# A change to a kernel

A Trainium2 kernel in raw Bass. Each change is traced through the code before it is run; then its result is given, and at the end why.

## The inputs

From the reference program:

~~~python
D_MODEL = 1024
BATCH = 1
SEQ = 256
DEPTH = 1
N_HEADS_ATTN = 8
HEAD_DIM = 64
D_ATTN = N_HEADS_ATTN * HEAD_DIM
Q_BLOCK = 128
D_SSM = D_MODEL // 2
SSM_GROUP = 16
N_SSM_GROUPS = D_SSM // SSM_GROUP
SSM_STATE = 64
DT_MIN = 1e-3
DT_MAX = 1e-1
N_EXPERT_GROUPS = 4
EXPERTS_PER_GROUP = 8
N_EXPERTS = N_EXPERT_GROUPS * EXPERTS_PER_GROUP
TOP_K = 2
D_EXPERT = D_MODEL // 4
D_IN_PROJ = 3 * D_ATTN + N_HEADS_ATTN + D_SSM + 2 * D_MODEL
EPS = 1e-6
NEG_INF = -1e30
DEPTH_2 = 2
N_MIXERS = 2
MEM_LEN = 256
MEM_HEADS = 4
MEM_WIDTH = MEM_HEADS * HEAD_DIM
MIX_WIDTH = D_MODEL - MEM_WIDTH
CONV_WIDTH = 31
MOBA_HEADS = MIX_WIDTH // HEAD_DIM
MOBA_BLOCK = 256
MOBA_TOPK = 3
Q_CHUNK = 64
N_GROUPS = 4
EXPERT_TOPK = 2
D_EXPERT_2 = 512
LN_EPS = 1e-5
DEEPNORM_ALPHA = (2 * DEPTH_2) ** 0.25
DEEPNORM_BETA = (8 * DEPTH_2) ** -0.25
N_CONV_LAYERS = (DEPTH_2 + 1) // 2
N_MOBA_LAYERS = DEPTH_2 // 2
_drawn_inputs = setup_inputs
def setup_inputs(seed=0):
    out = dict(first_inputs(seed))
    for name, value in second_inputs(seed + 1).items():
        if name != "x":
            out[name + "_2"] = value
    return out
def setup_inputs(seed=0):
    import zlib
    import numpy as np
    out = dict(_drawn_inputs(seed))
    spreads = {}
    factors = {'norm_mix_g': 3.116,
     'q_norm_g': 8.0,
     'k_norm_g': 5.363,
     'ssm_A_re': 64.0,
     'ssm_B_re': 3.074,
     'ssm_C_re': 2.871,
     'b_router_group': 12.714,
     'b_router_expert': 14.719,
     'conv_dw_b_2': 5.36,
     'conv_ln_g_2': 74.06,
     'conv_ln_b_2': 71.112,
     'b_rg_2': 7.703,
     'b_re_2': 21.683,
     'norm_ffn_g': 3.304}
    for name, (base, spread) in spreads.items():
        noise = np.random.default_rng([zlib.crc32(name.encode()), seed]).standard_normal(out[name].shape)
        drawn = base * np.exp(spread * noise) if base else spread * noise
        out[name] = __import__('jax').numpy.asarray(drawn.astype(out[name].dtype))
    for name, factor in factors.items():
        out[name] = (out[name] * factor).astype(out[name].dtype)
    return out
~~~

## The kernel

This version passes the check below. Parts that the changes do not touch are left out, as marked.

~~~python
from contextlib import ExitStack
import numpy as np
import concourse.bass as bass
from concourse import mybir
ALU = mybir.AluOpType
ACT = mybir.ActivationFunctionType
AX = mybir.AxisListType
F32 = mybir.dt.float32
I32 = mybir.dt.int32
P = 128
D = 1024
KD = D // P
# ... lines 13 to 15 left out
NE, NG, EPG = 32, 4, 8
NR = NG + NE
TOP_K = 2
GROUP = {"e1": 4, "e2": 2, "e3": 2}
CAPS = {e: P // x for e, x in GROUP.items()}
STEPS = {e: NE // x for e, x in GROUP.items()}
# ... lines 22 to 34 left out
MIX = 768
# ... lines 36 to 64 left out
FIRST_LOADS = {"e1": (0, 1, 2, 3, 4, 5, 6, 7, 8, 9, 10, 11), "e2": (3, 4, 5, 0, 2, 1), "e3": (1, 2, 3, 4, 0, 5)}
# ... lines 66 to 69 left out
def _build(ctx, nc, ins, out):
# ... lines 71 to 73 left out
    def flag(name):
        if name not in sems:
            sems[name] = ctx.enter_context(nc.semaphore(name))
        return sems[name]
# ... lines 78 to 81 left out
    x_sb = sb("x_sb", [P, TH, D])
# ... lines 83 to 89 left out
    before = sb("before", [P, P])
# ... lines 91 to 93 left out
    vec = sb("vec", [P, NVEC])
    rows = sb("rows", [P, 2, D])
    head_sel = rows[:, 0, :].rearrange("p (h t) -> p h t", h=8)
# ... lines 97 to 101 left out
    small = sb("small", [P, 256])
# ... lines 103 to 107 left out
    def at(off, *dims):
        n = int(np.prod(dims))
        a = arena[:, off:off + n]
        if len(dims) == 1:
            return a
        names = "abcd"[:len(dims)]
        return a.rearrange(f"p ({' '.join(names)}) -> p {' '.join(names)}",
                           **{c: d for c, d in zip(names[:-1], dims[:-1])})
    V = lambda name: vec[:, VEC[name][0]:VEC[name][1]]
    gates = at(0, 16, T)
    h_tok = at(0, TH, D)
# ... lines 119 to 134 left out
    P_buf = rows[:, :, :].rearrange("p a (b t) -> p (a b) t", b=4)
# ... lines 136 to 153 left out
    xh = at(0, TH, D)
    S = at(2048, 2, TH, P)
# ... lines 156 to 164 left out
    og = at(6400, D)
# ... lines 166 to 172 left out
    junk = at(12288, D)
    w_memk = xT
    w_memv = at(10880, KD, 256)
    gain = rows[:, 0, :]
    mem_tok = at(9216, TH, D)
# ... lines 178 to 183 left out
    rms_ms = small[:, 0:2]
    rms_r = small[:, 2:4]
    half_ms = small[:, 6:10]
    table_junk = small[:, 13:14]
    ln_r = small[:, 4:6]
    ln_off = small[:, 10:12]
    nmax, psums, precip = (small[:, 156 + 8 * n:164 + 8 * n] for n in range(3))
    def buffers(name):
        if name == "at1":
            return NBUF1, lambda n: 2 * (NBUF - NBUF1 + n % NBUF1)
        return NBUF, lambda n: 2 * (n % NBUF)
    Ft = small[:, 16:32].rearrange("p (a h) -> p a h", a=2)
# ... lines 196 to 201 stand in the diff
    s_ang = ssm_s[:, 4:6, :].rearrange("p c j -> p (c j)")
    mix_tmp = at(7168, 2, T)
    square_junk = at(14336, D)
    qk_sq = at(13312, TH, 1024)
    tiles = {"e1": (S, Sw, SwT, xg, sg, hT),
             "e2": (at(12288, 1, TH, P), at(12800, 2, TH, P), at(13312, T), at(4096, 2, KD, P), at(13568, 512), at(14080, 4, P))}
    tiles["e3"] = tiles["e2"]
# ... lines 209 to 223 left out
    psum = ctx.enter_context(nc.psum_tensor("psum", [P, 8, 512], F32))
# ... lines 225 to 252 left out
        for th in range(TH):
            use2(w, th)
    use2("f")
    for th in range(TH):
        use2("v", th)
    for w in ("qT", "kT"):
        for th in range(TH):
# ... lines 260 to 274 left out
    def plan_moe(name):
        for n in range(4):
            use((name + "xT", n), (4, 5, 2, 3)[n] if name == "e3" else 2 + n)
# ... lines 278 to 292 left out
    use2("mean")
# ... lines 294 to 300 left out
    for th in range(TH):
# ... lines 302 to 307 left out
    for th in range(TH):
# ... lines 309 to 312 left out
    plan_moe("e3")
    before_moe["e3"] = list(uses)
# ... lines 315 to 345 left out
    for part, (names, width) in enumerate(zip(STREAM, (3, NSLOT, NSLOT))):
        for n, c in enumerate(names):
# ... lines 348 to 363 left out
    def load_chunk(sp, c):
        s, _, prior = where[c]
        if isinstance(prior, str):
            full(sp, *last_use[prior])
        else:
            for half in range(2):
                if prior[half]:
                    sp.wait_ge(used[2 * s + half], prior[half] + SEED)
        sp.dma_start(ring[:, s, :], ins["stream"][CHUNKS.index(c)]).then_inc(loaded[2 * s], 16)
# ... lines 373 to 380 left out
    def moe_view(e, hs):
        if hs == ROWS_SLOT:
            return rows[:, :, :].rearrange("p r d -> p (r d)")
# ... lines 384 to 388 left out
        return ring[:, hs // 2, (hs % 2) * 2048:(hs % 2 + 1) * 2048]
    def moe_steps(e):
        return [e + n for n in ("_sel", "_gd", "_d21", "_split") + (() if e == "e1" else ("_rest0", "_rest1", "_parts")) + ("_items",) + (("_tap_col",) if e == "e1" else ())]
    def normed(ln, e):
        return [ln + "_var0", e + "_tok0", ln + "_var1", e + "_tok1a", e + "_tok"]
    milestones = {
        "vec": ["x_ms0", "h_tok0", "x_ms1", "h_tok1", "ssm_adt", "ssm_angle", "ssm_powers2", "ssm_state0",
# ... lines 396 to 405 stand in the diff
    def finish(eng, who, name):
        assert milestones[who][said[who]] == name, (name, milestones[who][said[who]])
        said[who] += 1
        eng.sem_inc(finished[who], 1)
# ... lines 410 to 416 stand in the diff
    SEED = 1
    def moe_wait(eng, e, name, value):
        eng.wait_ge(flag("moe_" + name), value + (before_layer(e, name) + SEED))
    heads_before = {"at1": 0, "at2": 8, "at3m": 12, "at3": 16}
    def attn_wait(eng, name, what, value):
        per_unit = 1 if what == "logits" else 2
        eng.wait_ge(flag("attn_" + what), per_unit * (value + heads_before[name]))
# ... lines 424 to 431 left out
    def _(sp):
        for th in range(TH):
            sp.dma_start(x_sb[:, th, :], ins["x"][th * P:(th + 1) * P, :]).then_inc(flag(f"x_loaded{th}"), 16)
        sp.dma_start(vec[:, :], ins["vec"]).then_inc(flag("vec_loaded"), 16)
        first = ins["stream"][CHUNKS.index("u")]
        sp.dma_start(ring[:, where["u"][0], 0:SLOT // 2], first[:, 0:SLOT // 2]).then_inc(flag("u_first_rows"), 16)
        sp.dma_start(ring[:, where["u"][0], SLOT // 2:SLOT], first[:, SLOT // 2:SLOT]).then_inc(loaded[2 * where["u"][0]], 16)
        for jj in range(4):
            r = slice(32 * jj, 32 * jj + 32)
            for c_ in range(2):
                own = ins["b_blk"][c_].rearrange("p (q j) s -> p q j s", q=NQ)[r, :, jj, :]
                sp.dma_start(b_rows[r, c_, :, :], own).then_inc(flag("b_loaded"), 16)
        sp.dma_start(wf[:, :, :], ins["wf"]).then_inc(small_sem, 16)
        sp.dma_start(brow[:, :], ins["brow"].partition_broadcast(P)).then_inc(small_sem, 16)
        sp.dma_start(wr[:, :, :], ins["wr"][0]).then_inc(flag("router_w"), 16)
        for c in STREAM[0][1:]:
            load_chunk(sp, c)
        for part, e in enumerate(("e1", "e2", "e3")):
            if part == 0:
                full(sp, "y", NQ - 1)
            base = moe_used[e]
            X = GROUP[e]
            last = STEPS[e] // 2 - 1
            def load_group(u, step, i, more=True):
                slots = moe_slots(e, u)
                if e == "e1":
                    for w, (hs, per, at_u) in enumerate(slots):
                        if w:
                            sp.wait_ge(used[hs], i * per + (base[hs] + at_u + SEED))
                            load_expert(w, hs, step)
                    if more:
                        hs = moe_slots(e, 1 - u)[0][0]
                        sp.wait_ge(used[hs], i + (base[hs] + u + SEED))
                        load_expert(0, hs, step + 1)
                    return
                for part_ in range(3):
                    for half in range(2):
                        for w in (2 * part_, 2 * part_ + 1):
                            if w:
                                hs, per, at_u = slots[w]
                                sp.wait_ge(used[hs + half], i * per + (base[hs + half] + at_u + SEED))
                                load_half(w, hs + half, step, half)
                if more:
                    hs = moe_slots(e, 1 - u)[0][0]
                    for half in range(2):
                        sp.wait_ge(used[hs + half], i + (base[hs + half] + u + SEED))
                        load_half(0, hs + half, step + 1, half)
            def load_half(w, hs, step, half):
                expert = step * X + w % X
                src = ins[e + ("_gate", "_up", "_down")[w // X]][expert, :, half * 2048:(half + 1) * 2048]
                sp.dma_start(half_view(hs), src).then_inc(loaded[hs], 16)
            def load_expert(w, hs, step):
                expert = step * X + w % X
                sp.dma_start(moe_view(e, hs), ins[e + ("_gate", "_up", "_down")[w // X]][expert, :, :]).then_inc(loaded[hs], 16)
            for w in FIRST_LOADS[e]:
                hs = moe_slots(e, 0)[w][0]
                if moe_after[e][hs // 2]:
                    full(sp, *last_use[moe_after[e][hs // 2]])
# ... lines 490 to 497 left out
            else:
                after(sp, "vec", "e1_tok")
                load_expert(0, ROWS_SLOT, 1)
            with sp.Fori(0, last) as i:
                load_group(1, i * 2 + 1, i)
                load_group(0, i * 2 + 2, i + 1)
            load_group(1, STEPS[e] - 1, last, more=False)
            after(sp, "vec", e + "_items")
            n = sp.value_load(ovf[0:1, 2 * NOVF:2 * NOVF + 1], min_val=0, max_val=ITEMS[e] // X)
            with sp.If(n > 0):
                with sp.Fori(0, n) as k:
                    for w, (hs, per, _) in enumerate(moe_slots(e, 0)):
                        expert = sp.value_load(ovf[0:1, bass.ds(k * X + (NOVF + w % X), 1)], min_val=0, max_val=NE - 1)
                        for hs_ in (hs,) if e == "e1" else (hs, hs + 1):
                            sp.wait_ge(used[hs_], moe_used[e][hs_] + STEPS[e] // 2 * per + SEED)
                        sp.wait_ge(flag(e + "_ovf_pe"), k * OVF_PE + (2, 2, 4)[w // X])
                        sp.dma_start(moe_view(e, hs), ins[e + ("_gate", "_up", "_down")[w // X]][expert, :, :]).then_inc(
                            flag(e + f"_ovf_loaded{w // X}"), 16)
                sp.wait_ge(flag("moe_sum_ready"), int(e[1]))
# ... lines 517 to 526 stand in the diff
        n = [0]
        def step(ins_):
            n[0] += 1
            ins_.then_inc(made, 1)
            po.wait_ge(made, n[0])
        step(po.memset(ident[:, :], 0.0))
        step(po.affine_select(out=ident[:, :], in_=ident[:, :], compare_op=ALU.not_equal, fill=1.0, base=0,
                              pattern=[[-1, P]], channel_multiplier=1))
        finish(po, "pool", "ident")
        step(po.memset(rows[:, 0, :], 1.0))
# ... lines 537 to 541 left out
        finish(po, "pool", "c_zeros")
# ... lines 543 to 549 left out
        step(po.affine_select(out=before[:, :], in_=before[:, :], compare_op=ALU.is_gt, fill=0.0, base=0,
                              pattern=[[1, P]], channel_multiplier=-1))
# ... lines 552 to 560 left out
        finish(po, "pool", "masks")
        step(po.tensor_scalar(alpha_id[:, :], ident[:, :], ALPHA, None, ALU.mult))
        finish(po, "pool", "alpha_id")
        step(po.memset(no_sum[:, :], 0.0))
        finish(po, "pool", "no_sum")
# ... lines 566 to 570 left out
        for k in range(POOL_LEVELS):
# ... lines 572 to 579 left out
            step(po.tensor_tensor(pw[:, 0, :, Lk:2 * Lk], t1, t2, ALU.subtract))
# ... lines 581 to 583 left out
        finish(po, "pool", "powers_low")
# ... lines 585 to 588 left out
        finish(po, "pool", "tap_id")
# ... lines 590 to 596 left out
        finish(po, "pool", "tap_w")
        po.wait_ge(flag("moe_sum_ready"), 1)
        for a in spans:
            for cols in (slice(0, PAD), slice(SPAN - STACK, SPAN)):
                step(po.memset(a[:, :, cols], 0.0))
        finish(po, "pool", "spans")
    @block.tensor
    def _(pe):
# ... lines 605 to 609 left out
        for e in ("e1", "e2", "e3"):
# ... lines 611 to 625 left out
        def to_T(w, cols, name, rhs, K=KD):
            b = open_bank(pe, *name)
            for n, c in enumerate(cols):
# ... lines 629 to 632 left out
        def to_tok(w, c0, c1, name, th, lhs, k0=0, K=KD, start=True, stop=True, close=True):
# ... lines 634 to 640 left out
        def attention(name, heads, qT, kT, v, causal, forget=False, between=iter(())):
            nbuf, buf = buffers(name)
            LAG = nbuf // 2
            for n in range(heads + LAG + 1):
                if n < heads:
                    p, th, W = attention_unit(n, causal)
                    banks = [open_bank(pe, name, "score", n, j) for j in range(2)]
                    for j, b in enumerate(banks):
                        r = slice(j * HD, (j + 1) * HD)
# ... lines 650 to 652 left out
                    if forget:
                        for j, b in enumerate(banks):
                            r = slice(j * HD, (j + 1) * HD)
# ... lines 656 to 682 left out
        def to_T_steps(w, cols, name, rhs, K=KD, at_once=1):
# ... lines 684 to 694 left out
        def residual(name, chunks, lhs, e, tok):
            w = [chunk(pe, c, D) for c in chunks]
            for n in range(4):
                th, hf = n // 2, n % 2
# ... lines 699 to 713 left out
        def moe(e, tok):
# ... lines 715 to 734 left out
            for b in range(4):
                pe.wait_ge(bank_free[b], before_moe[e][b])
                mm(psum[:, b, :], (ident if e == "e1" else alpha_id)[:, :], x_sb[:, b // 2, b % 2 * 512:(b % 2 + 1) * 512],
# ... lines 738 to 758 left out
            def gather_parts(par, half):
# ... lines 760 to 762 left out
                for k in range(4):
                    cols = slice((4 * half + k) * P, (4 * half + k + 1) * P)
                    for n in range(3):
                        for th in range(TH):
                            last = mm(psum[:, (4, 7)[half], k * P:(k + 1) * P], parts[n][th][:, cols], S_half[:, par, th, :],
# ... lines 768 to 773 left out
            moe_wait(pe, e, "S", 1)
# ... lines 775 to 789 left out
            def step_(u, i, keys=False, values=False):
# ... lines 791 to 808 left out
                moe_wait(pe, e, "xgA", c(1))
                for g in range(2):
# ... lines 811 to 814 left out
                    if g == 0:
                        moe_wait(pe, e, "hT", c(0))
                    else:
                        moe_wait(pe, e, "SwT", c(0))
# ... lines 819 to 821 left out
                    for k in range(KD):
                        if g == 0 and k == 4:
                            moe_wait(pe, e, "xgB", c(1))
# ... lines 825 to 827 left out
                        for n in blocks:
                            r = slice(n * BLOCK, (n + 1) * BLOCK)
# ... lines 830 to 840 left out
                moe_wait(pe, e, "S", c(4, 2))
                moe_wait(pe, e, "outA", c(0))
                gather_parts(1 - u, 0)
                moe_wait(pe, e, "h", c(1))
# ... lines 845 to 847 left out
                moe_wait(pe, e, "outB", c(0))
# ... lines 849 to 852 left out
                moe_wait(pe, e, "hT", c(1))
                for x in range(X):
                    arrived(2 * X + x)
                wv = [views[2 * X + x].rearrange("p (k n) -> p k n", n=D) for x in range(X)]
                for fs, half in ([(range(F), 0), (range(F), 1)] if e == "e1" else
                                 [((0, 1), 0), ((0, 1), 1), ((2, 3), 0), ((2, 3), 1)]):
                    if 0 in fs:
                        moe_wait(pe, e, ("xgA", "xgB")[half], c(2))
# ... lines 861 to 863 left out
                    for f in fs:
                        for n in blocks:
                            r = slice(n * BLOCK, (n + 1) * BLOCK)
# ... lines 867 to 870 left out
                            else:
                                w = ring_flat[:, bass.ds(chosen + (4 * SLOT + f * D + half * 512), 512)]
# ... lines 873 to 876 left out
                    if half == 0 and F - 1 in fs:
                        last.then_inc(flag("moe_down"), 1)
                moe_wait(pe, e, "SwT", c(1))
                moe_wait(pe, e, "outA", c(1))
                for th in range(TH):
                    for half in range(2):
                        if half and th == 0:
# ... lines 884 to 889 stand in the diff
                    step_(n % 2, n // 2, n == KEYS_AT, n == VALUES_AT)
            else:
                with pe.Fori(0, STEPS[e] // 2) as i:
                    for u in range(2):
                        step_(u, i)
            moe_wait(pe, e, "xgA", STEPS[e] + 1)
            moe_wait(pe, e, "xgB", STEPS[e] + 1)
# ... lines 897 to 899 left out
            with pe.If(n > 0):
                with pe.Fori(0, n) as k_:
                    pe.wait_ge(ovv, k_ * OV + 2 * X)
                    for half, b in enumerate((4, 7)):
# ... lines 904 to 925 left out
                    wv = [moe_view(e, moe_slots(e, 0)[2 * X + x][0]).rearrange("p (k n) -> p k n", n=D) for x in range(X)]
                    for half, b in enumerate((4, 7)):
# ... lines 928 to 939 left out
            moe_wait(pe, e, "scattered", STEPS[e])
# ... lines 941 to 944 left out
        for th in range(TH):
# ... lines 946 to 962 left out
        def ssm_in(q):
            for jj in range(4):
                open_bank(pe, "bu", q, 2 + jj)
            for c_ in range(2):
                for jj in range(4):
                    r = slice(32 * jj, 32 * jj + 32)
# ... lines 969 to 1000 left out
        last = mm(psum[0:8, b, 0:T], brow[0:1, 0:8], ones_row[0:1, :], start=False, stop=True)
# ... lines 1002 to 1016 left out
        for th in range(TH):
# ... lines 1018 to 1099 left out
        for ks in (range(MT, KD), range(MT)):
            for n in range(4):
                th, hf = n // 2, n % 2
# ... lines 1103 to 1117 left out
        for th in range(TH):
# ... lines 1119 to 1133 left out
        for th in range(TH):
# ... lines 1135 to 1138 left out
        for th in range(TH):
# ... lines 1140 to 1142 left out
        def project_out(n, k, started):
            th, hf = n // 2, n % 2
# ... lines 1145 to 1174 left out
    def _(ac):
# ... lines 1176 to 1178 left out
        def step(ins_):
            n_chain[0] += 1
            ins_.then_inc(chain, 1)
            ac.wait_ge(chain, n_chain[0])
        def copy_out(name, dst, src):
            read_out(act(dst, src, ACT.Copy), *name)
        def attention(name, heads, out_T, hooks={}):
# ... lines 1186 to 1188 left out
            for n in range(heads + LAG + 1):
                if n in hooks:
                    hooks[n]()
                if n < heads:
                    p, th, W = attention_unit(n, causal)
                    attn_wait(ac, name, "logits", n + 1)
                    for j in range(2):
                        k = buf(n) + j
                        act(P_buf[:, k, 0:W], P_buf[:, k, 0:W], ACT.Exp, bias=nmax[:, k:k + 1],
                            accum_out=psums[:, k:k + 1]).then_inc(flag("attn_exp"), 1)
# ... lines 1199 to 1207 left out
        def moe(e):
# ... lines 1209 to 1226 left out
            if e == "e1":
# ... lines 1228 to 1230 left out
                ac.dma_start(gain_rows[:, :], ins["rows"][3:5, :].rearrange("r (k p) -> (r k) p", p=P)).then_inc(flag("gain_rows"), 16)
# ... lines 1232 to 1235 left out
            moe_wait(ac, e, "gathA", 1)
# ... lines 1237 to 1242 left out
            def step_(u, i):
# ... lines 1244 to 1248 left out
                moe_wait(ac, e, "gathA", c(2))
                gathered(1 - u)
                moe_wait(ac, e, "T", c(1))
                act(hT[:, 0:F, :], psum[:, 5, 0:FW].rearrange("p (f c) -> p f c", f=F), ACT.Copy).then_inc(flag("moe_hT"), 1)
                moe_wait(ac, e, "down", c(1))
# ... lines 1254 to 1272 left out
        for th in range(TH):
            ac.wait_ge(flag(f"x_loaded{th}"), 16)
            step(act(square_junk, x_sb[:, th, :], ACT.Square, accum_out=rms_ms[:, th:th + 1]))
            finish(ac, "act", f"x_sq{th}")
            after(ac, "vec", f"x_ms{th}")
            step(act(rms_r[:, th:th + 1], rms_r[:, th:th + 1], ACT.Sqrt))
            finish(ac, "act", f"x_rms{th}")
# ... lines 1280 to 1285 left out
        finish(ac, "act", "ssm_dt")
        after(ac, "vec", "ssm_adt")
        step(act(s_mag, s_adt, ACT.Exp))
        finish(ac, "act", "ssm_mag")
        after(ac, "vec", "ssm_angle")
        step(act(e_tab[:, 0, :, :].rearrange("p c j -> p (c j)"), s_ang, ACT.Sin))
        finish(ac, "act", "ssm_sin")
# ... lines 1293 to 1295 left out
        for w, c0 in (("q", 0), ("k", 512)):
            for th in range(TH):
                src = full(ac, w, th)
                act(qk_tok[:, th, c0:c0 + 512], src, ACT.Copy)
                read_out(act(qk_sq[:, th, c0:c0 + 512], src, ACT.Square), w, th)
        step(act(q_gain, V("qg"), ACT.Copy, scale=HD ** -0.5))
        after(ac, "vec", "qk_ms")
        step(act(qk_r, qk_r, ACT.Sqrt))
        finish(ac, "act", "qk_rms")
        after(ac, "vec", "f_abs")
        step(act(f_e, f_abs, ACT.Exp, scale=-1.0))
        step(act(f_l, f_e, ACT.Ln, bias=1.0))
        finish(ac, "act", "f_ln")
        for th in range(TH):
            src = full(ac, "v", th)
            copy_out(("v", th), v_tok[:, th, :], src)
        for th in range(TH):
            src = full(ac, "qT", th).rearrange("p (j t) -> p j t", j=4)
            copy = act(qT1[:, :, th * P:(th + 1) * P], src, ACT.Copy, scale=q_gain)
            read_out(copy, "qT", th)
        for th in range(TH):
            src = full(ac, "kT", th).rearrange("p (j t) -> p j t", j=4)
            copy = act(kT1[:, :, th * P:(th + 1) * P], src, ACT.Copy, scale=V("kg"))
# ... lines 1319 to 1334 left out
        ac.dma_start(gain, ins["rows"][0:1, :].partition_broadcast(P)).then_inc(flag("gain_loaded"), 16)
        ac.dma_start(mem_tok, ins["mem"].rearrange("(h p) d -> p h d", p=P)).then_inc(flag("mem_loaded"), 16)
        for th in range(TH):
            for hf in range(2):
                n = 2 * th + hf
                after(ac, "vec", f"x1_{n}")
                step(act(junk[:, 0:512], x_sb[:, th, hf * 512:(hf + 1) * 512], ACT.Square, accum_out=half_ms[:, n:n + 1]))
            finish(ac, "act", f"x1_sq{th}")
            after(ac, "vec", f"x1_ms{th}")
            step(act(rms_r[:, th:th + 1], rms_r[:, th:th + 1], ACT.Sqrt, scale=1.0 / D))
            finish(ac, "act", f"x1_rms{th}")
            take_T("e1xT", (2 * th + 1,))
        moe("e1")
        def load_rows(a):
            for r in range(2):
                ac.dma_start(rows[:, r, :], ins["rows"][a + r:a + r + 1, :].partition_broadcast(P)).then_inc(flag(f"rows{a}"), 16)
        after(ac, "vec", "e1_sum")
        for th in range(TH):
            if th:
                after(ac, "vec", "e1_sum1")
            step(act(x_sb[:, th, 512:D], psum[:, 2 * th + 1, :], ACT.Copy))
            finish(ac, "act", f"x2_{th}")
# ... lines 1357 to 1364 left out
        def conv_gate(n):
            full(ac, "conv", n)
            step(act(gatez[:, n, :], psum[:, plan[("conv", n)][0], T:2 * T], ACT.Sigmoid))
            finish(ac, "act", f"conv_gate{n}")
# ... lines 1369 to 1375 left out
        for n in range(VEC_TILES, MT, 2):
            src = full(ac, "depthwise", n)
            for x in range(2):
                last = act(conv[:, n + x, :], src[:, x * T:(x + 1) * T], ACT.Identity, bias=V("dw_b")[:, n + x:n + x + 1])
            read_out(last, "depthwise", n)
        load_rows(1)
        for n in range(0, MT, 2):
            after(ac, "vec", f"conv_off{n}")
            act(sq[:, n:n + 2, :], conv[:, n:n + 2, :], ACT.Square).then_inc(flag("conv_sq"), 1)
        after(ac, "vec", "conv_var")
        step(act(stat[:, 1, :], stat[:, 1, :], ACT.Sqrt))
        finish(ac, "act", "conv_std")
        for n in range(MT):
            ac.wait_ge(flag("conv_norm"), n + 1)
            act(yT[:, n, :], conv[:, n, :], ACT.Silu, bias=V("ln_b")[:, n:n + 1], scale=V("ln_g")[:, n:n + 1]).then_inc(flag("conv_out"), 1)
        def layer_norm(name, e=None):
            for th in range(TH):
                after(ac, "vec", name + f"_var{th}")
                step(act(ln_r[:, th:th + 1], ln_r[:, th:th + 1], ACT.Sqrt))
                finish(ac, "act", name + f"_std{th}")
                if e:
                    take_T(e + "xT", (2 * th + 1,))
                if name == "ln22":
                    after(ac, "vec", f"ln22_off{th}")
                    step(act(x_sb[:, th, 512:D], psum[:, 2 * th + 1, :], ACT.Identity, bias=ln_off[:, th:th + 1], scale=ln_r[:, th:th + 1]))
                    finish(ac, "act", f"x3_{th}")
        layer_norm("ln21", "e2")
# ... lines 1403 to 1405 left out
        layer_norm("ln22")
        for n in (1, 3):
            src = full(ac, "x3T", n).rearrange("p (k t) -> p k t", k=4)
            for k in range(4):
                last = act(xT[:, 4 + k, (n // 2) * P:(n // 2 + 1) * P], src[:, k, :], ACT.Identity,
                           bias=gain_T[:, 1, 4 + k:5 + k], scale=gain_T[:, 0, 4 + k:5 + k])
            read_out(last, "x3T", n)
        for th in range(TH):
# ... lines 1414 to 1418 left out
            copy_out(("mk", n), kT3[:, 2 * n:2 * n + 2, :], src.rearrange("p (a t) -> p a t", a=2))
        for th in range(TH):
            src = full(ac, "mv0", th)
            copy_out(("mv0", th), v3[:, th, 0:512], src)
        attention("at3", 12, yT[:, 0:MT, :])
        load_rows(5)
        layer_norm("ln31", "e3")
# ... lines 1426 to 1432 stand in the diff
        n_chain = [0]
        tt, ts, stt = ve.tensor_tensor, ve.tensor_scalar, ve.scalar_tensor_tensor
        def step(ins_):
            n_chain[0] += 1
            ins_.then_inc(chain, 1)
            ve.wait_ge(chain, n_chain[0])
        def counted(ins_):
# ... lines 1440 to 1442 left out
        def tell(name):
            finish(ve, "vec", name)
# ... lines 1445 to 1450 left out
        def take_T(name, scale=None, which=range(4)):
            for n in which:
# ... lines 1453 to 1457 left out
                if scale is None:
                    read_out(ve.tensor_copy(dst, src), name, n)
                else:
                    read_out(tt(dst, src, over(scale[:, 4 * kk:4 * kk + 4], P, 4, P), ALU.mult), name, n)
        def attention(name, heads, op, scalar, causal, hooks={}):
            nbuf, buf = buffers(name)
            for n in range(heads + 1):
                if n in hooks:
                    hooks[n]()
                if n < heads:
# ... lines 1468 to 1474 left out
                    if name == "at1":
                        for j in range(2):
                            read_out(stt(out=dst[:, j, :], in0=src[:, j, :], scalar=scalar(2 * p + j, th), in1=mask[:, th, 0:W],
                                         op0=op, op1=ALU.add), name, "score", n, j)
                    else:
                        if causal:
                            ins_ = stt(out=dst, in0=src, scalar=scalar(2 * p, th), in1=rows_over(mask[:, th, 0:W], 2), op0=op, op1=ALU.add)
# ... lines 1482 to 1500 left out
        def stats(n, src=None):
            th, hf = n // 2, n % 2
            step(ve.bn_stats(bn6[:, th, hf, :], x_sb[:, th, hf * 512:(hf + 1) * 512] if src is None else src))
        def add_half(name, n, alpha):
            th, hf = n // 2, n % 2
            src = full(ve, name, n)
            dst = x_sb[:, th, hf * 512:(hf + 1) * 512]
            read_out(stt(out=dst, in0=dst, scalar=alpha, in1=src, op0=ALU.mult, op1=ALU.add), name, n)
            evacuated(ve, name, n)
        def variance(name, th):
            step(ve.bn_aggr(bn2[:, th, :], bn6[:, th, :, :]))
            step(ts(ln_r[:, th:th + 1], bn2[:, th, 1:2], 1e-5, None, ALU.add))
            tell(name + f"_var{th}")
        def scaled(name, a, th):
            after(ve, "act", name + f"_std{th}")
            step(ve.reciprocal(ln_r[:, th:th + 1], ln_r[:, th:th + 1]))
        def centred(a, th, cols):
            xh_ = x_sb[:, th, cols]
            step(stt(out=xh_, in0=xh_, scalar=bn2[:, th, 0:1], in1=rows[:, 0, cols], op0=ALU.subtract, op1=ALU.mult))
        def shifted(th, cols):
            xh_ = x_sb[:, th, cols]
            step(stt(out=xh_, in0=xh_, scalar=ln_r[:, th:th + 1], in1=rows[:, 1, cols], op0=ALU.mult, op1=ALU.add))
        whole, halves = slice(0, D), (slice(0, D // 2), slice(D // 2, D))
        def residual_norm(name, ln, a, e):
            ve.wait_ge(flag(f"rows{a}"), 32)
            for th in range(TH):
                for hf in range(2):
                    add_half(name, 2 * th + hf, ALPHA)
                    stats(2 * th + hf)
                    if th and hf == 0:
                        take_T(e + "xT", None, (0,))
                variance(ln, th)
                if th == 0:
                    centred(a, th, whole)
                    scaled(ln, a, th)
                    shifted(th, whole)
                    tell(e + "_tok0")
                else:
                    for cols in halves:
                        centred(a, th, cols)
                    scaled(ln, a, th)
                    for cols, name_ in zip(halves, ("_tok1a", "_tok")):
                        shifted(th, cols)
                        tell(e + name_)
            take_T(e + "xT", None, (2,))
        def residual_rms():
            for th in range(TH):
                for hf in range(2):
                    add_half("res1", 2 * th + hf, 1.0)
                    tell(f"x1_{2 * th + hf}")
                    if th and hf == 0:
# ... lines 1552 to 1554 left out
                step(ts(r_, half_ms[:, 2 * th:2 * th + 1], half_ms[:, 2 * th + 1:2 * th + 2], 1e-6 * D, ALU.add, ALU.add))
                tell(f"x1_ms{th}")
# ... lines 1557 to 1560 left out
                for cols, name_ in zip(halves, ("_tok1a", "_tok") if th else (None, "_tok0")):
                    step(stt(out=xh[:, th, cols], in0=x_sb[:, th, cols], scalar=r_, in1=gain[:, cols], op0=ALU.mult, op1=ALU.mult))
                    if name_:
                        tell("e1" + name_)
            take_T("e1xT", None, (2,))
        def sum_ready(e):
            moe_wait(ve, e, "scattered0", STEPS[e])
            tell(e + "_sum")
        def rest_ready(e):
            moe_wait(ve, e, "scattered", STEPS[e])
            if e == "e1":
                tell(e + "_sum1")
        def sum_stats(name, *which):
            for n in which:
                stats(n, psum[:, n, :])
            if which[-1] % 2:
                variance(name, which[-1] // 2)
        def split_pairs():
# ... lines 1579 to 1581 left out
            step(stt(out=r_big, in0=cnt[:, 1, :], scalar=float(BLOCK), in1=r_big, op0=ALU.is_le, op1=ALU.mult))
# ... lines 1583 to 1587 left out
        def moe(e):
# ... lines 1589 to 1649 left out
            def shares_of(par, j):
                if e == "e1":
                    s4, sw4 = (a[:, par, :, :].rearrange("p h (x c) -> p h x c", x=X) for a in (S, Sw))
                    moe_wait(ve, e, "S", j * 2 + 1)
# ... lines 1654 to 1674 left out
            moe_wait(ve, e, "gathB", 1)
# ... lines 1676 to 1687 left out
            def step_(u, n, i, first=False):
# ... lines 1689 to 1694 left out
                moe_wait(ve, e, "silu", n + 1)
                tt(hh[:, 0:FW], sg[:, 0:FW], psum[:, 6, 0:FW], ALU.mult).then_inc(flag("moe_h"), 1)
                moe_wait(ve, e, "gathB", n + 2)
                gathered(1 - u)
                moe_wait(ve, e, "Sw", n + 1)
# ... lines 1700 to 1754 left out
            with ve.If(n > 0):
                moe_wait(ve, e, "scattered", STEPS[e])
# ... lines 1757 to 1778 left out
        for th in range(TH):
# ... lines 1780 to 1797 left out
        step(stt(out=sc(7), in0=sc(6), scalar=-TWO_PI_HI, in1=s_th, op0=ALU.mult, op1=ALU.add))
        step(stt(out=sc(7), in0=sc(6), scalar=-TWO_PI_LO, in1=sc(7), op0=ALU.mult, op1=ALU.add))
        step(ts(sc(5), sc(7), SIN_MAX, -SIN_MAX, ALU.min, ALU.max))
        step(stt(out=sc(6), in0=sc(5), scalar=-1.0, in1=sc(5), op0=ALU.mult, op1=ALU.min))
# ... lines 1802 to 1910 left out
        for th in range(TH):
            step(ve.tensor_reduce(qk_r[:, th * 16:(th + 1) * 16], qk_sq[:, th, :].rearrange("p (h d) -> p h d", h=16), AX.X, ALU.add))
        step(ts(qk_r, qk_r, 1.0 / HD, 1e-6, ALU.mult, ALU.add))
        tell("qk_ms")
# ... lines 1915 to 1917 left out
        step(stt(out=f_abs, in0=f_raw, scalar=-1.0, in1=f_raw, op0=ALU.mult, op1=ALU.max))
        tell("f_abs")
        after(ve, "act", "qk_rms")
        step(ve.reciprocal(qk_r, qk_r))
        for th in range(TH):
            v3_ = qk_tok[:, th, :].rearrange("p (h d) -> p h d", h=16)
            step(tt(v3_, v3_, over(qk_r[:, th * 16:(th + 1) * 16], P, 16, HD), ALU.mult))
        tell("qk_tok")
        after(ve, "act", "f_ln")
        step(stt(out=f_log, in0=f_raw, scalar=0.0, in1=f_l, op0=ALU.min, op1=ALU.subtract))
# ... lines 1928 to 1931 left out
        tell("logf")
# ... lines 1933 to 1940 left out
        def ssm_gated():
# ... lines 1942 to 1944 left out
            tell("y_ssm")
# ... lines 1946 to 1967 left out
        for th in range(TH):
            if th:
                rest_ready("e1")
            step(ve.tensor_copy(x_sb[:, th, 0:512], psum[:, 2 * th, :]))
            tell(f"x2_{th}")
# ... lines 1973 to 1978 left out
        def glu_in(n):
# ... lines 1980 to 1983 left out
            tell(f"glu_in{n}")
# ... lines 1985 to 1993 left out
        for k in range(TAPS):
# ... lines 1995 to 1997 left out
            for n in range(VEC_TILES):
                w = dw[:, n * TAPS + k:n * TAPS + k + 1]
                if k:
                    ve.wait_ge(tap, VEC_TILES * (k - 1) + n + 1)
                    stt(out=conv[:, n, :], in0=hpad[:, n, k:k + T], scalar=w, in1=conv[:, n, :], op0=ALU.mult, op1=ALU.add).then_inc(tap, 1)
# ... lines 2003 to 2006 left out
        tell("conv_done")
        src = full(ve, "mean")
        read_out(ts(stat[:, 0, :], src[:, 0:T], 1.0 / MIX, None, ALU.mult), "mean")
        evacuated(ve, "mean")
        for n in range(0, MT, 2):
            step(tt(conv[:, n:n + 2, :], conv[:, n:n + 2, :], rows_over(stat[:, 0, :], 2), ALU.subtract))
            tell(f"conv_off{n}")
# ... lines 2014 to 2016 left out
        tell("conv_var")
# ... lines 2018 to 2024 left out
        sum_stats("ln22", 0, 1)
        rest_ready("e2")
        sum_stats("ln22", 2)
        for th in range(TH):
            if th:
                sum_stats("ln22", 3)
            scaled("ln22", 3, th)
            step(ts(ln_off[:, th:th + 1], bn2[:, th, 0:1], ln_r[:, th:th + 1], -1.0, ALU.mult, ALU.mult))
            tell(f"ln22_off{th}")
            step(ts(x_sb[:, th, 0:512], psum[:, 2 * th, :], ln_r[:, th:th + 1], ln_off[:, th:th + 1], ALU.mult, ALU.add))
            tell(f"x3_{th}")
# ... lines 2036 to 2049 left out
        for r, op in enumerate((ALU.mult, ALU.add)):
            for th in range(TH):
                last = counted(tt(x_sb[:, th, :], x_sb[:, th, :], rows[:, r, :], op))
            ve.wait_ge(chain, last)
        take_queries(0)
        attention("at3m", 4, ALU.mult, lambda h, th: HD ** -0.5, False)
        take_queries(1)
# ... lines 2057 to 2075 stand in the diff
    w = w.reshape(k, P, c1 - c0).transpose(1, 0, 2)
    if k * (c1 - c0) < SLOT:
        out = np.zeros((P, SLOT), np.float32)
        if k == KD:
            out.reshape(P, KD, 512)[:, :, :c1 - c0] = w
        else:
            out[:, :k * (c1 - c0)] = w.reshape(P, -1)
# ... lines 2083 to 2087 left out
def _layout(a):
    w_in = a["w_in"][0]
    chunks = {"u": _tiles(w_in, 1544, 2056), "q": _tiles(w_in, 0, 512), "k": _tiles(w_in, 512, 1024),
              "v": _tiles(w_in, 1024, 1536), "glu": _tiles(a["w_glu"][0], 0, 512),
              "pa": _tiles(a["w_proj_attn"][0], 0, D), "ps": _tiles(a["w_proj_ssm"][0], 0, D),
# ... lines 2093 to 2095 left out
    for name, w in (("wo", a["w_out"][0]), ("w2o", a["w_o_2"][0]), ("w3o", a["w_o_2"][1])):
        for n in range(2):
            chunks[f"{name}{n}"] = _tiles(w[512 * n:512 * (n + 1)], 0, D)
    cw = a["conv_w_in_2"][0]
    for n in range(3):
        cols = [cw[:, c + P * (2 * n + m):c + P * (2 * n + m + 1)] for m in range(2) for c in (0, MIX)]
        chunks[f"c{n}"] = _tiles(np.concatenate(cols, 1), 0, 512)
# ... lines 2103 to 2119 left out
    for c, name in enumerate(("ssm_B_re", "ssm_B_im")):
# ... lines 2121 to 2129 left out
    out["wr"] = np.stack([np.concatenate([g, e], 1).reshape(KD, P, NR).transpose(1, 0, 2) for g, e in zip(rg, re)])
    out["brow"] = np.concatenate([a["b_forget"][0], a["b_router_group"][0], a["b_router_expert"][0],
                                  a["b_rg_2"][0], a["b_re_2"][0], a["b_rg_2"][1], a["b_re_2"][1]])[None, :]
    rows = [a["norm_ffn_g"][0]]
    for n in range(2):
        rows += [a["ln1_g_2"][n], a["ln1_b_2"][n], a["ln2_g_2"][n], a["ln2_b_2"][n]]
    out["rows"] = np.stack(rows)
    out["x"] = a["x"][0]
    out["mem"] = a["mem_2"][0]
    for e, (g, u, d) in (("e1", (a["w_expert_gate"][0], a["w_expert_up"][0], a["w_expert_down"][0])),
                         ("e2", tuple(a[n][0].reshape(NE, *a[n].shape[3:]) for n in ("w_gate_2", "w_up_2", "w_down_2"))),
                         ("e3", tuple(a[n][1].reshape(NE, *a[n].shape[3:]) for n in ("w_gate_2", "w_up_2", "w_down_2")))):
        out[e + "_gate"], out[e + "_up"], out[e + "_down"] = _experts(g), _experts(u), _experts(d)
    return {n: np.ascontiguousarray(v) for n, v in out.items()}
def kernel(**inputs):
# ... lines 2145 to 2149 left out
    out = nc.dram_tensor("out_x", (T, D), F32, kind="ExternalOutput").ap()
    build(nc, named, out)
    r = _run(nc, [{f"in_{n}": v for n, v in arrays.items()}], core_ids=[0])
    return r.results[0]["out_x"].reshape(1, T, D)
~~~

## The check

Each version is built for the chip and then run in the instruction-level simulator with its race detector on. The run must end, and the outputs must be finite and agree with the reference within bounds. A version can fail by a data race, a semaphore race, a deadlock, NaN or inf, wrong values, a read of memory that it has not written, or a refusal by the build. The simulator fills memory that was never written with NaN and refuses most reads of bytes that still belong to an earlier tile. The race detector takes semaphore waits and drains, with what follows from them, as order. Queue order serves between TensorE's matmuls and transposes, except in the row-tile case below; on another engine it does not order a compute instruction's write after an earlier compute instruction's read, whatever the distance. It also counts as data races, when nothing orders them, two engines on one PSUM bank and 32-partition quadrant, reads included; two matmuls from different row tiles of one tiling mode into one bank and quadrant; and two Pool instructions in which different Q7 cores both read or both write the same 16 partitions, the cores being counted from each operand's start partition. A wait on an engine's compute instruction covers its earlier compute instructions. Most reads of SBUF or PSUM bytes last written under another tensor's name are refused, padding included.

## Change 1, to the kernel above

~~~diff
--- before.py
+++ after.py
@@ -196,6 +196,7 @@
     qk_r = small[:, 32:64]
     f_raw, f_abs, f_e, f_l, f_log, f_sum = (arena[0:8, T * n:T * (n + 1)] for n in range(6))
     q_gain = small[:, 12:13]
+    tail_s = small[:, 16:24]
     bn6 = small[:, 128:152].rearrange("p (a b c) -> p a b c", a=2, b=2)
     bn2 = small[:, 152:156].rearrange("p (a b) -> p a b", a=2)
     s_dt, s_adt, s_mag, s_th = (ssm_s[:, n, :] for n in range(4))
@@ -396,10 +397,10 @@
                 "ssm_state1", "qk_ms", "f_abs", "qk_tok", "logf"] + [f"ssm_state{n}" for n in range(2, 2 * NQ)] + ["y_ssm", "x1_0", "x1_1", "x1_ms0", "e1_tok0", "x1_2", "x1_3", "x1_ms1", "e1_tok1a", "e1_tok"] + moe_steps("e1")
         + ["e1_sum", "x2_0", "e1_sum1", "x2_1"] + [f"glu_in{n}" for n in range(MT)] + ["conv_done", "conv_off0", "conv_off2", "conv_off4", "conv_var"]
         + normed("ln21", "e2") + moe_steps("e2") + ["e2_sum", "ln22_var0", "ln22_off0", "x3_0", "ln22_var1", "ln22_off1", "x3_1"] + normed("ln31", "e3") + moe_steps("e3")
-        + ["e3_sum", "ln32_var0", "x_final0", "ln32_var1", "x_final"],
+        + ["e3_sum", "ln32_var0", "x_final0", "x_final1", "x_final"],
         "act": ["x_sq0", "x_rms0", "x_sq1", "x_rms1", "ssm_dt", "ssm_mag", "ssm_sin", "qk_rms", "f_ln", "x1_sq0", "x1_rms0", "x1_sq1", "x1_rms1", "e1_ge", "e1_p2", "x2_0", "x2_1"]
         + [f"conv_gate{n}" for n in range(MT)] + ["conv_std", "ln21_std0", "ln21_std1", "e2_ge", "e2_p2", "e2_hi", "gain_T", "e2_mid0", "e2_mid1", "ln22_std0", "x3_0", "ln22_std1", "x3_1",
-                                                  "ln31_std0", "ln31_std1", "e3_ge", "e3_p2", "e3_hi", "e3_mid0", "e3_mid1", "ln32_std0", "ln32_std1"],
+                                                  "ln31_std0", "ln31_std1", "e3_ge", "e3_p2", "e3_hi", "e3_mid0", "e3_mid1", "ln32_std0", "ln32_mean1", "ln32_std1"],
         "pool": ["ident", "c_zeros", "masks", "alpha_id", "no_sum", "powers_low", "tap_id", "tap_w", "spans"]}
     finished = {who: flag(who + "_finished") for who in milestones}
     said = {who: 0 for who in milestones}
@@ -410,7 +411,7 @@
     def after(eng, who, name):
         eng.wait_ge(finished[who], milestones[who].index(name) + 1)
     per_step = {"S": 2, "gathA": 1, "gathB": 1, "xgA": 1, "xgB": 1, "silu": 1, "h": 1, "T": 1, "hT": 1, "Sw": 1, "SwT": 1,
-                "down": 1, "outA": 1, "outB": 1, "scattered0": 1, "scattered": 1}
+                "down": 1, "outA": 1, "outB": 1, "scattered_bank": 1, "scattered0": 1, "scattered": 1}
     ahead = ("S", "gathA", "gathB", "xgA", "xgB")
     def before_layer(e, name):
         return sum(per_step[name] * (STEPS[x] + (name in ahead)) for x in GROUP if x < e)
@@ -517,10 +518,12 @@
             if part < 2:
                 for c in STREAM[part + 1]:
                     load_chunk(sp, c)
-        for th, name in enumerate(("x_final0", "x_final")):
+        after(sp, "vec", "x_final0")
+        sp.dma_start(out[0:P, :], x_sb[:, 0, :]).then_inc(flag("stored"), 16)
+        for cols, name in ((slice(0, 512), "x_final1"), (slice(512, D), "x_final")):
             after(sp, "vec", name)
-            sp.dma_start(out[th * P:(th + 1) * P, :], x_sb[:, th, :]).then_inc(flag("stored"), 16)
-        sp.wait_ge(flag("stored"), 32)
+            sp.dma_start(out[P:2 * P, cols], x_sb[:, 1, cols]).then_inc(flag("stored"), 16)
+        sp.wait_ge(flag("stored"), 48)
     @block.gpsimd
     def _(po):
         made = flag("pool_made")
@@ -884,6 +887,8 @@
                             moe_wait(pe, e, "outB", c(1))
                         last = mm(psum[:, 2 * th + half, :], SwT[:, th * P:(th + 1) * P], og[:, half * 512:(half + 1) * 512],
                                   start=False, stop=False, skip_group_check=True)
+                        if th == 0 and half == 0:
+                            last.then_inc(flag("moe_scattered_bank"), 1)
                     last.then_inc(flag(("moe_scattered0", "moe_scattered")[th]), 1)
             if e == "e1":
                 for n in range(STEPS[e]):
@@ -1426,7 +1431,22 @@
         after(ac, "vec", "e3_tok")
         load_rows(7)
         moe("e3")
-        layer_norm("ln32")
+        act(table_junk, tail_s[:, 7:8], ACT.Sqrt)
+        after(ac, "vec", "e3_sum")
+        moe_wait(ac, "e3", "scattered", STEPS["e3"])
+        junk_at = lambda hf: at(512 * hf, 512)
+        step(act(junk_at(0), psum[:, 2, :], ACT.Identity, scale=-1.0 / D, accum_out=tail_s[:, 0:1]))
+        after(ac, "vec", "ln32_var0")
+        step(act(ln_r[:, 0:1], ln_r[:, 0:1], ACT.Sqrt))
+        finish(ac, "act", "ln32_std0")
+        step(act(junk_at(1), psum[:, 3, :], ACT.Identity, scale=-1.0 / D, accum_out=tail_s[:, 1:2]))
+        step(act(tail_s[:, 2:3], tail_s[:, 0:1], ACT.Identity, bias=tail_s[:, 1:2]))
+        finish(ac, "act", "ln32_mean1")
+        for hf in range(2):
+            step(act(junk_at(hf), psum[:, 2 + hf, :], ACT.Square, bias=tail_s[:, 2:3], accum_out=tail_s[:, 3 + hf:4 + hf]))
+        step(act(tail_s[:, 5:6], tail_s[:, 3:4], ACT.Identity, bias=tail_s[:, 4:5]))
+        step(act(ln_r[:, 1:2], tail_s[:, 5:6], ACT.Sqrt, scale=1.0 / D, bias=tail_s[:, 7:8]))
+        finish(ac, "act", "ln32_std1")
     @block.vector
     def _(ve):
         chain = flag("vec_chain")
@@ -2057,19 +2077,27 @@
         take_queries(2)
         attention("at3", 12, ALU.mult, lambda h, th: HD ** -0.5, True)
         residual_norm("res3", "ln31", 5, "e3")
+        step(ve.memset(tail_s[:, 7:8], 1e-5))
         moe("e3")
+        moe_wait(ve, "e3", "scattered_bank", STEPS["e3"])
+        stats(0, psum[:, 0, :])
         sum_ready("e3")
+        sum_stats("ln32", 1)
         ve.wait_ge(flag("rows7"), 32)
         for th in range(TH):
             if th:
-                rest_ready("e3")
-            sum_stats("ln32", 2 * th, 2 * th + 1)
+                after(ve, "act", "ln32_mean1")
             for hf, cols in enumerate(halves):
-                step(stt(out=x_sb[:, th, cols], in0=psum[:, 2 * th + hf, :], scalar=bn2[:, th, 0:1], in1=rows[:, 0, cols],
-                         op0=ALU.subtract, op1=ALU.mult))
+                mean, op = (tail_s[:, 2:3], ALU.add) if th else (bn2[:, 0, 0:1], ALU.subtract)
+                step(stt(out=x_sb[:, th, cols], in0=psum[:, 2 * th + hf, :], scalar=mean, in1=rows[:, 0, cols], op0=op, op1=ALU.mult))
             scaled("ln32", 7, th)
-            shifted(th, whole)
-            tell(("x_final0", "x_final")[th])
+            if th == 0:
+                shifted(th, whole)
+                tell("x_final0")
+            else:
+                for cols, name in zip(halves, ("x_final1", "x_final")):
+                    shifted(th, cols)
+                    tell(name)
 def _tiles(w, c0, c1, slot=True):
     w = w[:, c0:c1]
     k = w.shape[0] // P
~~~

### Trace

1. The hunks in order.
 - `tail_s = small[:, 16:24]`: eight columns of `small`, over the first half of `Ft = small[:, 16:32]`.
 - Milestones: vec ends `e3_sum, ln32_var0, x_final0, x_final1, x_final`; act ends `ln32_std0, ln32_mean1, ln32_std1`.
 - `per_step` gains `scattered_bank: 1`.
 - SP stores row half 0 whole, then row half 1 in two column halves; `stored` must reach 48.
 - PE: the th 0, half 0 scatter matmul increments `moe_scattered_bank`.
 - ACT: `layer_norm("ln32")` becomes a table warm-up, two Identity sums and two Square sums over PSUM banks 2 and 3, with junk in arena 0:1024.
 - DVE: memset of `tail_s[:, 7:8]`, early stats of bank 0, and a row half 1 that takes its mean from ACT.

2. Does `tail_s` hit live `Ft` data? The name `Ft` and the `forget` branch tie it to at1; its users are left out. The memset follows `residual_norm("res3", ...)`, late in layer 3. The tensor name stays `small`, so no read under a foreign name arises. Other named columns: `rms` 0:6, `half_ms` 6:10, `ln_off` 10:12, `q_gain` 12, `table_junk` 13, `qk_r` 32:64, `bn6` 128:152, `bn2` 152:156, and `nmax`, `psums`, `precip` within 156:180. None meets 16:24.

3. Who writes `tail_s[:, 7:8]` before ACT's warm-up reads it? `step(ve.memset(tail_s[:, 7:8], 1e-5))` completes before DVE enters `moe("e3")`. ACT's own `moe("e3")` takes its operands from DVE products, such as `moe_h` through the T and hT chain, so ACT has passed later DVE work. Columns 0 to 5 are each written by a stepped ACT instruction before their reader. Column 6 is never read.

4. `moe_scattered_bank` counts. STEPS are 8, 16 and 16. For e3, `before_layer` gives 8 + 16 = 24 because the name is not in `ahead`. DVE waits for 16 + 24 + SEED = 41. PE increments once per `step_`: the first e1 step gives one, the last e1 step makes eight, e2 brings 24, and the last e3 step brings 40. The further 1 is the seed, whose lines are left out; the new name is in `per_step`, but whether the seeding goes over that table is not printed. Each matmul carries one increment: half 0 has the bank flag, half 1 has `scattered0`.

5. May DVE read bank 0 while PE continues? After the last th 0, half 0 matmul PE writes banks 1, 2 and 3. The wait on 41 covers bank 0's last main-loop write, and the increment sits on the matmul itself, which the Trainium skill (PSUM — Partial Sum Buffer) requires for a completion signal. With overflow, DVE's `ve.If(n > 0)` branch comes earlier and waits for `scattered`; its remaining lines are left out, and the later `sum_ready` leans on the same branch. Bank 0 is not disturbed by what is printed.

6. Milestone order on DVE: `sum_ready` tells `e3_sum`. `sum_stats("ln32", 1)` has `which[-1] % 2 == 1`, so `variance("ln32", 0)` tells `ln32_var0`. Then come `x_final0`, `x_final1`, `x_final`. On ACT: std0, mean1, std1. Both lists match, so the `finish` assertion holds.

7. Can the waits form a cycle? ACT waits for `e3_sum`, then `ln32_var0`. DVE tells both before it needs `ln32_std0`. DVE then needs mean1 and std1, which ACT emits with no further DVE wait. SP's three stores give 3 × 16 = 48. No cycle.

8. Is arena 0:1024 free for the junk? ACT writes it after `e3_sum` and after e3's last `scattered`; a wait on PE's instruction covers its earlier ones, and e3_sum covers DVE. Nothing reads the junk afterwards. The second pair of junk writes follows the stepped first pair.

9. Arithmetic of row half 1. Each Identity with scale -1/D gives a partial negative mean. Their sum in column 2 is the negative mean, and DVE uses ALU.add with it. Square with that bias sums the squared deviations; the two halves add in column 5; Sqrt(sum/D + 1e-5) is the standard deviation. `scaled` takes the reciprocal. Values are right. Pointer bias with immediate scale suits ScalarE.

10. PSUM traffic around row half 0. ACT reads bank 2 for column 0 while DVE reads bank 1 (stats), then banks 0 and 1. ACT then reads bank 3. The banks are disjoint, and DVE touches 2 and 3 only after its mean wait.

11. What runs after `ln32_mean1`? ACT does `finish(ac, "act", "ln32_mean1")` and then `for hf in range(2): step(act(junk_at(hf), psum[:, 2 + hf, :], ACT.Square, ...))`: a read of bank 2, then of bank 3, on 128 partitions. DVE does `after(ve, "act", "ln32_mean1")` and then, for hf 0 and 1, `in0=psum[:, 2 * th + hf, :]` with th = 1: bank 2, then bank 3, on all 128 partitions.
 Does any line order these? DVE's next ACT wait is `ln32_std1` inside `scaled`, after both of its reads. ACT has no DVE wait between mean1 and std1. So Square on bank 2 and the DVE stt on bank 2 both come behind the same increment and stay unordered; the same holds for bank 3. The steps on each engine order only that engine.

12. Does a read against a read count? The check counts two engines on one bank and quadrant with reads included. The Trainium skill (PSUM — Partial Sum Buffer) states that ScalarE read with VectorE read raises `PSUM_COLLISION` and mostly returns wrong data. Before the change DVE alone read these banks here, since ACT's `layer_norm("ln32")` read no PSUM.

13. Stores: x_final1 covers columns 0:512 of row half 1, and DVE's later `shifted` writes 512:1024, disjoint from the DMA. That place is sound.

14. Weighing. The bank 2 and bank 3 overlap is unordered on every schedule and lies on the straight path. The seed of the new flag is unprinted and only a possible hang. Counts, milestones, values and the junk area close. The forecast is a race report on a PSUM bank shared by ACT's Square and DVE's centring.

Verdict before the run: it fails with a data race (chance of passing: 4 in 100).

### Result

The version failed with a data race.

~~~text
PsumBankConflict: PSUM bank conflict (core 0): DVE READ(psum) and the earlier Activation READ(psum) both use PSUM bank 2, partitions 0-31, and nothing orders them: the earlier instruction is Activation instruction #432 and engine DVE is only synchronized with Activation instructions through #431.
Prior Instruction I-7097 : ACT Activation out=[dt.float32@space_set+24576:[[39936, 128], [1, 512]], dt.float32@small_set+19:[[256, 128], [1, 1]]] in=[dt.float32@psum_set+1024:[[4096, 128], [1, 512]], dt.float32@small_set+18:[[256, 128], [1, 1]], 1, 0] func=ActivationFunctionType.Square  update:S[act_chain]++1
Current Instruction I-9882 : DVE TensorScalarPtr wait:S[act_finished]>=45 out=[dt.float32@x_sb_set+1024:[[2048, 128], [1, 512]]] in=[dt.float32@psum_set+1024:[[4096, 128], [1, 512]], dt.float32@small_set+18:[[256, 128], [1, 1]], dt.float32@rows_set:[[2048, 128], [1, 512]]] op0=AluOpType.add reverse0=False op1=AluOpType.mult reverse1=False apply_transpose=False is_tensor_scalar_addr=False is_scalar_tensor_tensor=True is_tensor_tensor_scan=False negate_second_output=False  update:S[vec_chain]++1
~~~

## Trying a fix

Step 11 found this: Activation #432 is the first Square, at psum+1024 (bank 2), and DVE's `act_finished>=45` covers only #431. Bank 3 has the same gap. `ln32_mean1` must follow both Squares; moving it orders both banks without a new count.

~~~diff
--- before.py
+++ after.py
@@ -1442,7 +1442,7 @@
         step(act(junk_at(1), psum[:, 3, :], ACT.Identity, scale=-1.0 / D, accum_out=tail_s[:, 1:2]))
         step(act(tail_s[:, 2:3], tail_s[:, 0:1], ACT.Identity, bias=tail_s[:, 1:2]))
-        finish(ac, "act", "ln32_mean1")
         for hf in range(2):
             step(act(junk_at(hf), psum[:, 2 + hf, :], ACT.Square, bias=tail_s[:, 2:3], accum_out=tail_s[:, 3 + hf:4 + hf]))
+        finish(ac, "act", "ln32_mean1")
         step(act(tail_s[:, 5:6], tail_s[:, 3:4], ACT.Identity, bias=tail_s[:, 4:5]))
         step(act(ln_r[:, 1:2], tail_s[:, 5:6], ACT.Sqrt, scale=1.0 / D, bias=tail_s[:, 7:8]))
~~~

Each Square is stepped, so the moved increment comes after both PSUM reads complete, and DVE's centring of banks 2 and 3 waits for it. The milestone order and totals stay the same. ACT still needs nothing from DVE between `ln32_std0` and `ln32_std1`, so no cycle arises. The remaining risk is a later fault in the final normalization or stores that the first report hid. Chance of passing: 91 in 100.

The patched version passed the check.

The run confirms that moving `ln32_mean1` behind both Squares closes the reported overlap, and the check reports no second fault; the patched version was not run on a chip. The patch cures the fault. It orders slightly more than bank 2 needs: DVE's centring there now waits for the Square on bank 3 too, so that overlap is given up. The rest of the change stays, though the name `ln32_mean1` now understates what it announces.

## Why change 1 failed

The deciding rule is in the check: two engines on one PSUM bank and quadrant race, reads included, unless a wait orders them. Before the change ACT's `layer_norm("ln32")` read no PSUM, so DVE's reads had no ACT read beside them. A chip could be harmed too, where the two reads overlap in time: the PSUM page measures ScalarE read with VectorE read on one bank and quadrant as raising `PSUM_COLLISION` and mostly returning wrong data. This kernel on a chip is not run.

The trace in hindsight. The forecast was right, and by the real cause. Step 11 decided it; step 12 supplied the read-against-read rule. Step 2 has one false label: "`rms` 0:6". `rms_ms` and `rms_r` end at 4, and 4:6 is `ln_r`; the conclusion that 16:24 is clear of these stands. Recounted, 16 + 24 + 1 = 41 and 3 × 16 = 48 hold. Step 4 left the seed of `moe_scattered_bank` open because its lines are left out; the patched version keeps that flag and its wait and passed, so it does not hang there. Steps 2, 3, 5 and 8 also leaned on left-out users of `Ft` and of arena 0:1024 and on left-out parts of `moe`; the pass shows no fault there in the simulator.

To carry over. When a reduction over PSUM is moved to ScalarE and its result is announced to VectorE, list every later ScalarE read of the same bank and 32-partition quadrant and check that waits order each of them against VectorE's accesses there, in one direction or the other, since reads against reads collide as well.
